# A change to a kernel

A Trainium2 kernel in raw Bass. Each change is traced through the code before it is run; then its result is given, and at the end why.

## The inputs

From the reference program:

~~~python
D_MODEL = 1024
BATCH = 1
SEQ = 256
DEPTH = 2
PLE_DIM = 256
N_EVEN = (DEPTH + 1) // 2
N_ODD = DEPTH // 2
DA_HEADS = 4
DA_HEAD_DIM = 64
DA_V_DIM = 2 * DA_HEAD_DIM
DA_QK_WIDTH = DA_HEADS * 2 * DA_HEAD_DIM
DA_WIDTH = DA_HEADS * DA_V_DIM
HG_HEADS = 4
HG_KDIM = 128
HG_VDIM = 128
HG_KWIDTH = HG_HEADS * HG_KDIM
HG_WIDTH = HG_HEADS * HG_VDIM
HG_CHUNK = 64
DL_HEADS = 16
DL_HEAD_DIM = D_MODEL // DL_HEADS
DL_PAIRS = ((128, 1), (512, 4), (2048, 16))
FFN_DIM = 4 * D_MODEL
ROPE_THETA = 500000.0
ROT_DIM = 64 // 4
ALPHA = (2 * DEPTH) ** 0.25
BETA = (8 * DEPTH) ** -0.25
LN_EPS = 1e-5
Q_BLOCK = 128
GRID_W = 64
CTX_LEN = 256
HEAD_DIM = 64
GLA_HEADS = 4
NA_HEADS = 6
SWA_HEADS = 6
SWA_KV_HEADS = 2
GLA_W = GLA_HEADS * HEAD_DIM
NA_W = NA_HEADS * HEAD_DIM
SWA_W = SWA_HEADS * HEAD_DIM
SWA_KV_W = SWA_KV_HEADS * HEAD_DIM
MIX_WIDTH = GLA_W + NA_W + SWA_W
GLA_RANK = 16
GLA_TAU = 16.0
GLA_CHUNK = 64
NA_KH = 8
NA_KW = 16
NA_QW = 16
NA_CB = NA_KW + NA_QW
def setup_inputs(seed=0):
    out = dict(first_inputs(seed))
    for name, value in second_inputs(seed + 1).items():
        if name != "x":
            out[name + "_2"] = value
    return out
def setup_inputs(seed=0):
    import zlib
    import numpy as np
    out = dict(_drawn_inputs(seed))
    spreads = {}
    factors = {'da_lambda': 8.0,
     'da_subln_g': 8.0,
     'hg_lb_logits': 8.0,
     'hg_norm_g': 8.0,
     'ple_norm_g': 4.135,
     'norm_mix_2': 4.272,
     'norm_ffn_2': 3.006,
     'gla_wa2_f_2': 2.898,
     'gla_norm_2': 8.0,
     'na_rpb_2': 8.0,
     'swa_sink_2': 8.0}
    for name, (base, spread) in spreads.items():
        noise = np.random.default_rng([zlib.crc32(name.encode()), seed]).standard_normal(out[name].shape)
        drawn = base * np.exp(spread * noise) if base else spread * noise
        out[name] = jnp.asarray(drawn.astype(out[name].dtype))
    for name, factor in factors.items():
        out[name] = (out[name] * factor).astype(out[name].dtype)
    return out
~~~

## The kernel

This version passes the check below. Parts that the changes do not touch are left out, as marked.

~~~python
import math
from contextlib import ExitStack
import numpy as np
import concourse.bass as bass
from concourse import mybir
from concourse.alu_op_type import AluOpType as ALU
F32 = mybir.dt.float32
F32R = mybir.dt.float32r
U32 = mybir.dt.uint32
ACT = mybir.ActivationFunctionType
AX = mybir.AxisListType
P = 128
D = 1024
DC = D // P
SEQ = 256
CTX = 256
T2 = CTX + SEQ
NQ = SEQ // P
# ... lines 19 to 21 left out
DFF = 2816
# ... lines 23 to 85 left out
TB = 8
RING, SPLIT = 5, 3
RING_SIDE, SPLIT_SIDE = 2, 2
RING_MOD = 8
MAIN_TILES, MOD_TILES = 410, 96
FFN_PART = 16
DFF_PARTS = [range(0, 8), range(8, 16), range(16, 22)]
# ... lines 93 to 99 stand in the diff
SECOND_CONSTS = ["cos2", "sin2", "rot2", "window", "near"]
LNEXP, EXPTANH = "natural_log_exp_and_others", "exp_and_others"
TABLES = {"exp": (LNEXP, EXPTANH), "ln": (LNEXP,), "tanh": (EXPTANH,), "silu": ("silu_and_others",),
          "sigmoid": ("sigmoid_and_others",)}
BIGNUM = 3.0e38
# ... lines 105 to 110 left out
class Lane:
    def __init__(self, k, eng, lag):
        self.k, self.eng, self.lag = k, eng, lag
        self.clock, self.known, self.parts, self.last = 0.0, {}, [], None
        self.rows_cols = P, P
    def wait_ge(self, signal, mark):
        assert mark.of is signal
        if self.known.get(signal, 0) < mark.n:
            self.eng.wait_ge(signal.sem, mark.n)
            self.known[signal] = mark.n
    def wait_for(self, mark):
        self.wait_ge(mark.of, mark)
    def tick(self, signal, us, *names, by=1, later=0.0):
        self.clock += us
        signal.n += by
        self.last = Mark(signal, signal.n, self.clock + self.lag + later)
        for name in names:
            assert name not in self.k.marks, name
            self.k.marks[name] = self.last
        return signal.sem, by
# ... lines 131 to 136 left out
class Slots:
    def __init__(self, k, ids, state=None, later=(), once=None):
        self.k, self.first, self.later, self.once = k, list(ids), list(later), once
        self.state = {} if state is None else state
    def take(self, lane, name):
        marks = self.k.marks
        def order(i):
            after, turn = self.state.get(i, (None, 0))
            return -1.0 if after is None else marks[after].time if after in marks else math.inf, turn
        while True:
            more = self.once is None or self.once in marks
            ids = self.first + self.later if more else self.first
            at = min(ids, key=order)
            after, _ = self.state.get(at, (None, 0))
            if after is None or after in marks:
                break
            yield [self.state[i][0] for i in ids] + ([] if more else [self.once])
        self.state[at] = name, 1 + max((t for _, t in self.state.values()), default=0)
        if after is not None:
            lane.wait_for((yield after))
        return at
# ... lines 158 to 195 left out
def A_us(n):
    return 0.2 + n / 1200.0
def V_us(n):
    return 0.15 + n / 960.0
def G_us(n):
    return 0.3 + n / 230.0
class Program:
    def __init__(self, nc, ctx, io):
        self.nc, self.io, self.ctx = nc, io, ctx
        self.T, self.A, self.V = Lane(self, nc.tensor, 0.25), Lane(self, nc.scalar, 0.2), Lane(self, nc.vector, 0.12)
        self.G, self.D = Lane(self, nc.gpsimd, 0.2), Lane(self, nc.sync, 0.0)
        self.lanes = [self.T, self.A, self.V, self.G, self.D]
        self.marks, self.bank_of, self.tmp_of, self.sq_of, self.made_in = {}, {}, {}, {}, {}
        self.counter = signal = lambda name: Signal(ctx.enter_context(nc.semaphore(name)))
        self.s_products = signal("products_done")
# ... lines 211 to 215 left out
        self.s_copied, self.s_exps, self.s_squares = signal("products_copied"), signal("exps_done"), signal("squares_done")
        self.s_rstd, self.s_xh, self.s_act = signal("rstd_done"), signal("x_high_done"), signal("scalar_steps")
        self.s_act_bg = signal("scalar_steps_bg")
        self.s_x_done, self.s_xl, self.s_vec = signal("x_done"), signal("x_low_done"), signal("vector_steps")
# ... lines 220 to 229 left out
        self.side = Stream(self, "side", RING_SIDE, SPLIT_SIDE, second_tiles("c", 0) + second_tiles("c", 1))
# ... lines 231 to 245 left out
        self.side.low, self.side.high = (own("low_side", RING_SIDE, TB * P, dt=F32R),
                                         own("high_side", SPLIT_SIDE, TB * P, dt=F32R))
# ... lines 248 to 291 left out
                    self.hidden["ffn", layer] = [sb(s, f"hidden_{n}{layer}", FFN_PART, SEQ, dt=F32R)
                                                 for n in ("high", "low")]
# ... lines 294 to 303 left out
        self.mix = {}
        with ExitStack() as two:
            self.c |= {n: sb(two, "c_" + n, CONST[n].shape[1]) for n in SECOND_CONSTS}
            with ExitStack() as s:
                for layer in range(DEPTH):
                    with ExitStack() as s:
# ... lines 310 to 315 left out
                        with ExitStack() as t:
                            b = lambda n, *shape: sb(t, f"x_{n}{layer}", *shape)
                            m |= late if layer else dict(T=halves(b("scores", 2, 1024)), PT=halves(b("turned", 2, 1024)),
                                                         NB=b("nb", 2, 1024))
# ... lines 320 to 328 left out
            for layer in range(DEPTH):
                m = self.mix["c", layer] = {}
                self.keys_and_values(m, lambda n, *shape: sb(two, f"c_{n}{layer}", *shape))
                m |= dict(end=sb(two, f"c_gla_end{layer}", 4, P))
                if layer == 0:
# ... lines 334 to 341 left out
                                      PT=halves(b("turned", 2, 512)))
                    with ExitStack() as s:
                        self.hidden["c", layer] = [sb(s, f"c_hidden_{n}{layer}", DFF_PART, SEQ, dt=F32R)
                                                   for n in ("high", "low")]
                else:
                    self.recurrence(m, 1, c.small, lambda n, *shape: sb(two, f"c_gla_{n}{layer}", *shape), False)
# ... lines 348 to 354 stand in the diff
    def keys_and_values(self, m, b):
        m |= dict(nk=b("nk", 3, SEQ), sk=b("sk", 1, SEQ), SW=b("swapped", SEQ), V=b("v", 2, 512))
    def recurrence(self, m, n_sets, small, b, outputs=True):
        m |= dict(gk=b("gk", 2, SEQ), z=b("z", 1, SEQ), GV=b("gv", 2, 256), keT=b("keT", 2, P)[:], S=b("state", 3, P)[:])
        m["decay"] = [b(n, SEQ)[:, :] for n in ("log_decay", "sum", "sum_from_end")]
# ... lines 360 to 367 left out
    def tables(self, function):
        if self.loaded not in TABLES[function]:
            self.loaded = TABLES[function][0]
            self.nc.scalar.preload_act_table_set(self.loaded)
            self.A.spend(1.3)
    def add(self, lane, part, rank=0):
        lane.parts.append([part, None, rank])
# ... lines 375 to 404 left out
    for i, half in enumerate((slice(0, DC // 2), slice(DC // 2, DC))):
# ... lines 406 to 427 left out
def sync_tiles(k, st):
    nc, D_ = k.nc, k.D
    n = MAIN_TILES if st.plan is None else len(st.plan)
    if st is k.side:
        D_.wait_for((yield "mod used", MOD_TILES - 1))
# ... lines 433 to 449 left out
def scalar_high(k, st):
    nc, A = k.nc, k.A
    for j in range(MAIN_TILES if st.plan is None else len(st.plan)):
# ... lines 453 to 455 left out
        nc.scalar.copy(st.high[:, j % st.n_split, :], st.ring[:, j % st.n_ring, :]).then_inc(
            *A.tick(st.s_high, A_us(TB * P), (st.name, "high", j)))
def vector_low(k, st):
    nc, V = k.nc, k.V
# ... lines 460 to 473 left out
def products(k, w, names, outs, columns, ks, moving):
    nc, T, st = k.nc, k.T, w.stream
    for i, c in enumerate(ks):
        for key, out, (name, layer, col) in zip(names, outs, columns):
# ... lines 478 to 484 left out
            if c == ks[-1]:
                m.then_inc(*T.tick(k.s_products, 3 * pass_us(n), key, *used))
# ... lines 487 to 496 left out
def product(k, w, key, free, name, layer, col, ks, moving, slots=None, n=SEQ):
    yield from to_begin(k, w, moving(ks[0]))
    b = yield from (slots or w.gemm).take(k.T, free)
    k.bank_of[key] = b
    yield from products(k, w, [key], [k.bank[b][:, 0:n]], [(name, layer, col)], ks, moving)
def rows_product(k, w, keys, frees, name, layer, cols, stationary):
# ... lines 503 to 506 left out
        k.bank_of[key] = yield from w.gemm.take(T, free)
        banks.append(k.bank[k.bank_of[key]])
    for c in range(DC):
        wh, wl, used = yield from weights(k, st, [(name, layer, c, col) for col in cols])
        for i, bank in enumerate(banks):
# ... lines 512 to 517 left out
            if c == DC - 1:
                m.then_inc(*T.tick(k.s_products, 3 * pass_us(n), keys[i], *mine))
# ... lines 520 to 524 left out
def moving_x(k, w, name):
    def get(c):
        k.T.wait_ge(k.s_xl, (yield name(c)))
        return w.XH[:, c, :], w.XL[:, c, :]
    return get
def moving_early(k, tag):
    def get(c):
        k.T.wait_ge(k.s_xl, (yield tag, "early", c))
        return k.early_high[:, c, :], k.early_low[:, c, :]
    return get
def scalar_early(k, w, layer, tag, section, prod):
    nc, A = k.nc, k.A
# ... lines 537 to 539 left out
    for i in range(DC):
        A.wait_ge(k.s_x_done, (yield prod, "added", i))
        if i == 0:
            nc.scalar.copy(k.early_high[:, :, SEQ:EARLY_W], sh).then_inc(
                *A.tick(k.s_xh, 0.25, (tag, "early high", "shift")))
        nc.scalar.activation(k.early_high[:, i, 0:SEQ], w.X[:, i, :], ACT.Copy, scale=w.gs[:, i:i + 1]).then_inc(
            *A.tick(k.s_xh, A_us(SEQ), (tag, "early high", i)))
def vector_early(k, w, layer, tag, section):
    nc, V = k.nc, k.V
    sh = k.mod[:, layer, section:section + DC, w.at].unsqueeze(2).to_broadcast([P, DC, EARLY_W - SEQ])
    V.wait_ge(k.s_xh, (yield tag, "early high", "shift"))
    nc.vector.tensor_tensor(k.early_low[:, :, SEQ:EARLY_W], sh, k.early_high[:, :, SEQ:EARLY_W].bitcast(F32),
                            ALU.subtract).then_inc(*V.tick(k.s_xl, 0.2))
    for i in range(DC):
        V.wait_ge(k.s_xh, (yield tag, "early high", i))
        nc.vector.scalar_tensor_tensor(k.early_low[:, i, 0:SEQ], w.X[:, i, :], w.gs[:, i:i + 1],
                                       k.early_high[:, i, 0:SEQ].bitcast(F32), ALU.mult, ALU.subtract).then_inc(
            *V.tick(k.s_xl, V_us(SEQ), (tag, "early", i)))
def vector_early_copies(k, w, tag, norm, jobs):
    nc, V = k.nc, k.V
    for i, dst in jobs:
        V.wait_ge(k.s_rstd, (yield norm, "rstd"))
        V.wait_ge(k.s_products, (yield tag, "product", i))
# ... lines 563 to 570 stand in the diff
        k.T.wait_ge(k.s_xl, (yield name(c)))
        s = slice(i * P, (i + 1) * P)
        return w.XH[:, c, s], w.XL[:, c, s]
    return get
def x_high(k):
    nc, A, x = k.nc, k.A, k.px
    for i in range(DC):
        A.wait_ge(k.s_xload[i // 4], (yield "x loaded", i // 4))
        nc.scalar.copy(x.XH[:, i, :], x.X[:, i, :]).then_inc(*A.tick(k.s_xh, A_us(SEQ), ("xh", "start", i)))
def x_low(k):
    nc, V, x = k.nc, k.V, k.px
# ... lines 582 to 587 left out
    nc, V = k.nc, k.V
# ... lines 589 to 596 left out
def scalar_setup(k):
    nc, A = k.nc, k.A
# ... lines 599 to 602 left out
    nc.scalar.activation(k.cs[:, :, 0:2], cc.rearrange("p (c s) -> p c s", s=2), ACT.Silu).then_inc(
# ... lines 604 to 608 left out
    for layer in range(DEPTH):
# ... lines 610 to 642 left out
def scalar_modulations(k):
    nc, A = k.nc, k.A
    for layer in range(DEPTH):
        for i in range(MOD_PASSES):
# ... lines 647 to 649 left out
            nc.scalar.copy(k.rows[:, :], k.bank[k.bank_of["rows", layer, i]][:, 0:256]).then_inc(
                *A.tick(k.s_act_bg, A_us(256), ("row", layer, i)))
def vector_modulations(k):
    nc, V = k.nc, k.V
    for layer in range(DEPTH):
        for i in range(MOD_PASSES):
            V.wait_ge(k.s_mod_turned, (yield "mod turned", layer, i))
            bank = k.bank[k.bank_of["mod turned", layer, i]]
            for s in range(2):
                m = k.mod[:, layer, 8 * i:8 * i + 8, s].rearrange("p (j b) -> p j b", b=2)
                turned = bank[:, 0:256].rearrange("p (b j r) -> p j b r", b=2, r=32)[:, :, :, s]
                bias = k.col("b_mod", 48 * layer + 8 * i, 8).rearrange("p (j b) -> p j b", b=2)
                nc.vector.tensor_tensor(m, turned, bias, ALU.add).then_inc(
                    *V.tick(k.s_vec_bg, 0.25, *([("mod", layer, i)] if s else [])))
def rstd(k, mean, out, eps, read, key):
    nc, A = k.nc, k.A
# ... lines 666 to 668 left out
    nc.scalar.activation(out, mean, ACT.Ln, bias=k.c["cols"][:, eps:eps + 1]).then_inc(
        *A.tick(k.s_rstd, A_us(n), read))
    A.wait_ge(k.s_rstd, A.last)
    k.tables("exp")
    nc.scalar.activation(out, out, ACT.Exp, scale=-0.5).then_inc(*A.tick(k.s_rstd, A_us(n), key))
# ... lines 674 to 732 left out
def tensor_turns(k, w, tag, units, banks, Tt):
    nc, T = k.nc, k.T
    for i, u in enumerate(units):
        blocks = blocks_of(u, Tt[i % len(Tt)])
        for j in range(len(u["rows"])):
            T.wait_ge(k.s_scaled, (yield tag, "scaled", i, j))
# ... lines 739 to 751 left out
def tensor_values(k, w, tag, units, banks, PT):
    nc, T = k.nc, k.T
    for one in sets_of(units):
# ... lines 755 to 762 left out
        for kt in range(keys):
            for i in one:
                u, PTi = units[i], PT[i % len(PT)].rearrange("p (a q) -> p a q", q=SEQ)
                k.bank_of[tag, "out", i] = b
                if kt % 2 == 0:
                    T.wait_for((yield tag, "copied", i, kt // 2))
# ... lines 769 to 779 left out
    nc, V = k.nc, k.V
# ... lines 781 to 805 left out
def turned_copies(k, lane, signal, copy, us, tag, u, i, PT, on_scalar):
    for pair in pairs_of(u):
# ... lines 808 to 812 left out
        bank = k.bank[k.bank_of[tag, "turned", i, pair]]
        _, runs = turned_runs(u["blocks"], pair)
        for kt, q0, cols in runs:
            at = (kt % 2) * SEQ + q0
            last = [(tag, "copied", i, pair)] if kt == runs[-1][0] else []
            copy(PT[i % len(PT)][:, kt * SEQ + q0:kt * SEQ + q0 + cols], bank[:, at:at + cols]).then_inc(
                *lane.tick(signal, us(cols), *last))
def vector_normalise(k, w, tag, u, i, Tt):
    nc, V = k.nc, k.V
# ... lines 822 to 837 left out
    if u["diff"]:
        scaled = V.last
        nc.vector.tensor_scalar(rd[:, h:2 * h], rd[:, h:2 * h], k.neglam, None, ALU.mult).then_inc(*V.tick(k.s_vec, 0.15))
        V.wait_ge(k.s_vec, V.last)
        V.wait_ge(k.s_scaled, scaled)
# ... lines 843 to 848 left out
def scalar_attention(k, w, tag, units, Tt, PT):
    nc, A = k.nc, k.A
    n, lag = len(units), len(Tt) // 2
    for step in range(n + lag):
        if step < n:
# ... lines 854 to 863 left out
            if sink is not None:
                k.tables("exp")
                nc.scalar.activation(es[:, 0:j + 1], nm[:, 0:j + 1], ACT.Exp, bias=sink).then_inc(
# ... lines 867 to 869 left out
def scalar_store_high(k, tag, units, high, free):
    nc, A = k.nc, k.A
    for i, u in enumerate(units):
        if u["last"]:
# ... lines 874 to 876 left out
            nc.scalar.copy(high(u["to"]), k.bank[k.bank_of[tag, "out", i]][:, 0:SEQ]).then_inc(
                *A.tick(k.s_xh, A_us(SEQ), (tag, "stored high", i)))
def vector_store_low(k, tag, units, high, low, name):
    nc, V = k.nc, k.V
# ... lines 881 to 887 left out
def tensor_rope(k, w, tag, chunks, rot, source=None):
    nc, T = k.nc, k.T
    for i, dst in chunks:
        T.wait_ge(k.s_copied, (yield source or tag, "copied", i))
# ... lines 892 to 895 left out
        nc.tensor.matmul(k.bank[b][:, 0:SEQ], rot, dst, start=True, stop=True).then_inc(
            *T.tick(k.s_turns, T_us(SEQ, 4), (tag, "turn", i)))
        yield None
def vector_rope(k, w, tag, chunks, cos, sin):
    nc, V = k.nc, k.V
    for i, dst in chunks:
        V.wait_ge(k.s_turns, (yield tag, "turn", i))
        j = yield from w.tmp.take(V, (tag, "rope", i))
        tmp = w.TMP[:, j, :]
        nc.vector.tensor_tensor(tmp, k.bank[k.bank_of[tag, "turn", i]][:, 0:SEQ], sin, ALU.mult).then_inc(
            *V.tick(k.s_vec, V_us(SEQ), (tag, "sin", i)))
        nc.vector.tensor_tensor(dst, dst, cos, ALU.mult).then_inc(*V.tick(k.s_vec, V_us(SEQ)))
        V.wait_ge(k.s_vec, V.last)
        nc.vector.tensor_tensor(dst, dst, tmp, ALU.add).then_inc(*V.tick(k.s_vec, V_us(SEQ), (tag, "rope", i)))
        yield None
def scalar_copies(k, tag, jobs):
    nc, A = k.nc, k.A
    for i, dst, scale, func, after in jobs:
        for name in after:
            A.wait_for((yield name))
        A.wait_ge(k.s_products, (yield tag, "product", i))
        n = dst.shape[1]
        nc.scalar.activation(dst, k.bank[k.bank_of[tag, "product", i]][:, 0:n], func, scale=scale).then_inc(
            *A.tick(k.s_copied, A_us(n), (tag, "copied", i)))
def tensor_rms(k, w, tag, n_parts, n, stat):
    nc, T = k.nc, k.T
    yield tag, "square", n_parts - 1
    for i in range(n_parts):
# ... lines 924 to 927 left out
        nc.tensor.matmul(k.bank[b][:, 0:n], stat, w.SQ[:, k.sq_of[tag, i], 0:n], start=True, stop=True).then_inc(
            *T.tick(k.s_sums, T_us(n, 4), (tag, "sum", i)))
def scalar_rms(k, w, tag, parts, needs, eps, rs):
    nc, A = k.nc, k.A
# ... lines 932 to 942 left out
def vector_rms(k, tag, parts, g, gates, rs, factor=1.0):
    nc, V = k.nc, k.V
    for i, x in enumerate(parts):
        n = math.prod(x.shape[1:])
        V.wait_ge(k.s_rstd, (yield tag, "rstd", i))
# ... lines 948 to 950 left out
        if gates is not None:
            name, gate = gates[i]
            V.wait_ge(k.s_vec, V.last)
            V.wait_for((yield name))
            nc.vector.scalar_tensor_tensor(x, x, factor, gate, ALU.mult, ALU.mult).then_inc(
                *V.tick(k.s_vec, V_us(n), (tag, "normed", i)))
def scalar_mixed(k, tag, parts, high, free):
    nc, A = k.nc, k.A
    for i, x in enumerate(parts):
# ... lines 960 to 962 left out
        nc.scalar.copy(high[i], x).then_inc(*A.tick(k.s_xh, A_us(math.prod(x.shape[1:])), (tag, "high", i)))
def vector_mixed(k, tag, parts, high, low, names):
    nc, V = k.nc, k.V
# ... lines 966 to 969 left out
def vector_residual(k, w, tag, prod, alpha, before, summed):
    nc, V = k.nc, k.V
    rs = w.RS[:, 0, 0:SEQ]
    for i in range(DC):
        V.wait_ge(k.s_products, (yield prod, "product", i))
# ... lines 975 to 977 left out
        nc.vector.scalar_tensor_tensor(x, x, alpha, k.bank[k.bank_of[prod, "product", i]][:, 0:SEQ], ALU.mult,
                                       ALU.add).then_inc(*V.tick(k.s_x_done, V_us(SEQ), (prod, "added", i)))
        if summed and i >= 1:
# ... lines 981 to 984 left out
            nc.vector.tensor_tensor(rs, a, x, ALU.add).then_inc(
# ... lines 986 to 1011 left out
    nc, A = k.nc, k.A
# ... lines 1013 to 1024 left out
    nc, V = k.nc, k.V
# ... lines 1026 to 1078 left out
    nc, A, tag = k.nc, k.A, ("ffn", layer)
# ... lines 1080 to 1082 left out
        k.made_in[tag, i] = w.TMP[:, j, :]
# ... lines 1084 to 1086 left out
    nc, V, tag = k.nc, k.V, ("ffn", layer)
# ... lines 1088 to 1090 left out
        nc.vector.tensor_tensor(t, t, t, ALU.mult).then_inc(*V.tick(k.s_vec, V_us(SEQ), (tag, "made", i)))
def scalar_hidden(k, w, tag, buffers, parts, prod):
    nc, A = k.nc, k.A
# ... lines 1094 to 1102 left out
    nc, V = k.nc, k.V
# ... lines 1104 to 1126 left out
    nc, A = k.nc, k.A
# ... lines 1128 to 1149 left out
def vector_embedding(k, w, layer):
    nc, V = k.nc, k.V
    pT, ph, pl, e = k.p[layer]
    tag, rs = ("ple", layer), w.RS[:, 1, 0:SEQ]
# ... lines 1154 to 1183 left out
    nc, A, tag = k.nc, k.A, ("gate", layer)
# ... lines 1185 to 1191 left out
    nc, V = k.nc, k.V
# ... lines 1193 to 1205 left out
    nc, A, tag = k.nc, k.A, ("gate", layer)
# ... lines 1207 to 1211 left out
    nc, V, tag = k.nc, k.V, ("gate", layer)
# ... lines 1213 to 1217 left out
    nc, A, n = k.nc, k.A, SEQ
# ... lines 1219 to 1223 left out
    A, n = k.A, SEQ
# ... lines 1225 to 1227 left out
    nc, V = k.nc, k.V
# ... lines 1229 to 1247 left out
    nc, A = k.nc, k.A
# ... lines 1249 to 1258 left out
    nc, A = k.nc, k.A
# ... lines 1260 to 1274 left out
    nc, V = k.nc, k.V
# ... lines 1276 to 1313 left out
    nc, A = k.nc, k.A
# ... lines 1315 to 1329 left out
def tensor_hgrn(k, half):
# ... lines 1331 to 1335 left out
    S, V_ = k.hgrn_S, k.HV
# ... lines 1337 to 1388 left out
def vector_hgrn(k, half):
    nc, V = k.nc, k.V
    n_chunks, tag = SEQ // CH, ("hgrn", half)
    (lf, *_), _, _, dc = hgrn_part(k, half)
    AT, S = lf.rearrange("p (a t) -> p a t", t=P), k.hgrn_S
# ... lines 1394 to 1402 left out
    for c in range(n_chunks - 1):
# ... lines 1404 to 1407 left out
        for h in range(2):
            add, state = bs[:, h * P:(h + 1) * P], S[:, 2 * half + h, :, :]
# ... lines 1410 to 1416 left out
        before = V.last
def scalar_hgrn(k, half):
    nc, A = k.nc, k.A
# ... lines 1420 to 1427 left out
    nc, V = k.nc, k.V
# ... lines 1429 to 1435 left out
def vector_modulate(k, w, layer, tag, section, after):
    nc, V = k.nc, k.V
    sh = k.mod[:, layer, section:section + DC, w.at]
    for x in after:
        V.wait_for((yield x))
    V.wait_ge(k.s_vec, (yield tag, "gains"))
    for step in range(DC + 2):
        if step < DC:
            V.wait_ge(k.s_rstd, (yield tag, "rstd"))
            j = k.tmp_of[tag, step] = yield from w.tmp.take(V, (tag, "x", step))
            nc.vector.scalar_tensor_tensor(w.TMP[:, j, :], w.X[:, step, :], w.gs[:, step:step + 1], w.RS[:, 0, 0:SEQ],
                                           ALU.mult, ALU.mult).then_inc(*V.tick(k.s_vec, V_us(SEQ), (tag, "scaled", step)))
        i = step - MODULATE_LAG[w.name]
        if 0 <= i < DC:
            V.wait_ge(k.s_xh, (yield tag, "high", i))
            nc.vector.scalar_tensor_tensor(w.XL[:, i, :], w.TMP[:, k.tmp_of[tag, i], :], sh[:, i:i + 1],
                                           w.XH[:, i, :].bitcast(F32), ALU.add, ALU.subtract).then_inc(
                *V.tick(k.s_xl, V_us(SEQ), (tag, "x", i)))
MODULATE_LAG = {"x": 2, "c": 1}
def scalar_modulate(k, w, layer, tag, section, free):
    nc, A = k.nc, k.A
    sh = k.mod[:, layer, section:section + DC, w.at]
    for name in free:
        A.wait_for((yield name))
    for i in range(DC):
        A.wait_ge(k.s_vec, (yield tag, "scaled", i))
        nc.scalar.activation(w.XH[:, i, :], w.TMP[:, k.tmp_of[tag, i], :], ACT.Identity, bias=sh[:, i:i + 1]).then_inc(
            *A.tick(k.s_xh, A_us(SEQ), (tag, "high", i)))
def vector_gated_residual(k, w, prod, layer, gate, before):
    nc, V = k.nc, k.V
# ... lines 1466 to 1470 left out
        nc.vector.scalar_tensor_tensor(w.X[:, i, :], k.bank[k.bank_of[prod, "product", i]][:, 0:SEQ],
                                       k.mod[:, layer, gate + i, w.at:w.at + 1], w.X[:, i, :], ALU.mult,
                                       ALU.add).then_inc(*V.tick(k.s_x_done, V_us(SEQ), (prod, "added", i)))
        yield None
def scalar_square_sums(k, w, prod, tag):
    nc, A = k.nc, k.A
# ... lines 1477 to 1485 left out
def vector_square_sums(k, w, tag):
    nc, V = k.nc, k.V
    rs = w.RS[:, 0, 0:SEQ]
# ... lines 1489 to 1511 left out
def tensor_gla(k, w, layer):
    nc, T, m_ = k.nc, k.T, k.mix[w.name, layer]
    tag, p = gla_tag(w, layer), ("gla p", w.name, layer)
    z, V_, keT, S = m_["z"], m_["GV"], m_["keT"], m_["S"]
    outputs = has_outputs(w, layer)
    T.wait_ge(k.s_wa2, (yield "wa2 loaded", layer))
    T.wait_for((yield p, "copied", 8))
# ... lines 1519 to 1526 left out
    for i, (d, pair) in enumerate(GLA_UNITS):
# ... lines 1528 to 1554 left out
        for part in range(NQ):
            T.wait_ge(k.s_copied, (yield ("gla V", w.name, layer), "copied", part))
# ... lines 1557 to 1586 left out
        for n, c in enumerate(order):
            if n == 0 and w.name == "c":
                continue
            if n == 0:
                T.wait_ge(k.s_vec, (yield gla_tag(k.pc, layer)(i), "state", CHUNKS - 1))
                state = k.mix["c", layer]["end"][:, i, :]
            else:
                T.wait_ge(k.s_vec, (yield tag(i), "state", n - 1))
                state = S[:, n - 1, :]
# ... lines 1596 to 1602 left out
def vector_gla_decays(k, w, layer):
    nc, V, m_ = k.nc, k.V, k.mix[w.name, layer]
    ch, tag, p = chunked_cols, gla_tag(w, layer), ("gla p", w.name, layer)
    outputs, kT = has_outputs(w, layer), m_["gk"]
    for i, (d, pair) in enumerate(GLA_UNITS):
# ... lines 1608 to 1626 left out
        nc.vector.tensor_tensor(ch(la), ch(b), ch(b)[:, :, edge].to_broadcast([P, CHUNKS, CH]), ALU.subtract).then_inc(
            *V.tick(k.s_vec, V_us(SEQ), (tag(i), "edge")))
        V.wait_for((yield p, "copied", 2 + pair))
# ... lines 1630 to 1641 left out
        V.wait_ge(k.s_copied, (yield p, "copied", pair))
# ... lines 1643 to 1646 left out
def scalar_gla_decays(k, w, layer):
    nc, A, m_ = k.nc, k.A, k.mix[w.name, layer]
    tag, outputs, n_sets = gla_tag(w, layer), has_outputs(w, layer), len(m_["sets"])
    for i, (d, pair) in enumerate(GLA_UNITS):
# ... lines 1651 to 1657 left out
        nc.scalar.activation(la, k.bank[k.bank_of[tag(i), "logits"]][:, 0:SEQ], ACT.Identity,
                             bias=k.col("ba", (layer * 2 + d) * 2 + pair)).then_inc(
# ... lines 1660 to 1665 left out
        nc.scalar.activation(b, b, ACT.Ln, bias=k.c["cols"][:, 2:3]).then_inc(
# ... lines 1667 to 1695 left out
def vector_gla(k, w, layer):
    nc, V, m_ = k.nc, k.V, k.mix[w.name, layer]
    tag, outputs, S = gla_tag(w, layer), has_outputs(w, layer), m_["S"]
    for i, (d, pair) in enumerate(GLA_UNITS):
# ... lines 1700 to 1716 left out
        for n, c in enumerate(steps):
# ... lines 1718 to 1723 left out
            if n == 0 and w.name == "c":
                nc.vector.tensor_copy(to, add).then_inc(*V.tick(k.s_vec, V_us(P), (tag(i), "state", n)))
            else:
                if n == 0:
                    state = k.mix["c", layer]["end"][:, i, :]
                    V.wait_ge(k.s_vec, (yield gla_tag(k.pc, layer)(i), "state", CHUNKS - 1))
                else:
                    state = S[:, n - 1, :]
                    V.wait_ge(k.s_vec, before)
                nc.vector.scalar_tensor_tensor(to, state, one["decay"][:, c:c + 1], add, ALU.mult, ALU.add).then_inc(
                    *V.tick(k.s_vec, V_us(P), (tag(i), "state", n), *last))
            before = V.last
        if outputs and d == 1:
            V.wait_ge(k.s_act, (yield tag(pair), "out"))
            V.wait_ge(k.s_values, (yield tag(i), "sums"))
            dst = o[:, pair, :]
            nc.vector.tensor_tensor(dst, dst, k.bank[k.bank_of[tag(i), "out"]][:, 0:SEQ], ALU.add).then_inc(
                *V.tick(k.s_vec, V_us(SEQ), (tag(i), "out")))
def scalar_gla(k, w, layer):
    nc, A, m_ = k.nc, k.A, k.mix[w.name, layer]
    tag, outputs, keT = gla_tag(w, layer), has_outputs(w, layer), m_["keT"]
    for i, (d, pair) in enumerate(GLA_UNITS):
# ... lines 1746 to 1748 left out
        nc.scalar.copy(keT, k.bank[k.bank_of[tag(i), "turn"]][:, 0:SEQ].rearrange("p (a f) -> p a f", f=P)).then_inc(
            *A.tick(k.s_act, A_us(SEQ), (tag(i), "k turned")))
        if outputs and d == 0:
            A.wait_ge(k.s_values, (yield tag(i), "sums"))
            nc.scalar.copy(m_["o"][:, pair, :], k.bank[k.bank_of[tag(i), "out"]][:, 0:SEQ]).then_inc(
# ... lines 1754 to 1774 left out
def vector_swap(k, w, layer, after):
    nc, V, m_ = k.nc, k.V, k.mix[w.name, layer]
# ... lines 1777 to 1779 left out
    V.wait_ge(k.s_copied, (yield ("att p", w.name, layer), "copied", 21))
# ... lines 1781 to 1783 left out
def mix_units(k, w, layer):
# ... lines 1785 to 1791 left out
    for kind in (1, 0):
        for h in range(6):
# ... lines 1794 to 1796 left out
            if kind == 0:
# ... lines 1798 to 1801 left out
                if near:
                    bias_needs = [("near bias", layer, h), over]
                    bias = [m_["NB"][:, h % 2, qt * 512:(qt + 1) * 512] for qt in range(NQ)]
            else:
# ... lines 1806 to 1813 left out
                bias = [window[:, qt, :] for qt in range(NQ)]
# ... lines 1815 to 1862 left out
    for layer in range(DEPTH):
# ... lines 1864 to 1875 left out
        yield from tensor_ffn(k, w, layer, lambda c, layer=layer: (("ln1", layer), "x", c))
        yield from tensor_embedding(k, w, layer)
        yield from tensor_gate(k, w, layer, lambda c, layer=layer: (("ln2", layer), "x", c))
    for layer in range(DEPTH):
# ... lines 1880 to 1882 left out
    for layer in range(DEPTH):
        yield from tensor_second(k, k.pc, layer)
def tensor_second(k, w, layer):
    T, path = k.T, w.name
    x = lambda c: (("n2", path, layer, "mix"), "x", c)
    early = EARLY.get((path, layer, "mix"), 0)
# ... lines 1889 to 1912 left out
    x = lambda c: (("n2", path, layer, "ffn"), "x", c)
    tag, early = ("swi", path, layer), EARLY.get((path, layer, "ffn"), 0)
    for n, part in enumerate(DFF_PARTS):
        for col in part:
            for name, weight, free in (("gate", "w_gate_2", "silu"), ("up", "w_up_2", "made")):
                if col < early:
                    yield from product(k, w, (tag, name, "product", col), (tag, free, col), weight, layer, col, range(DC),
                                       moving_early(k, ("n2", path, layer, "ffn")), w.early[layer], EARLY_W)
                else:
                    yield from product(k, w, (tag, name, "product", col), (tag, free, col), weight, layer, col, range(DC),
                                       moving_x(k, w, x))
        moving = hidden_parts(k, tag, k.hidden[path, layer], part[0])
        key = ("swiglu", path, layer), n
        for i in range(DC):
# ... lines 1927 to 1974 stand in the diff
                                       ALU.mult).then_inc(*V.tick(k.s_vec, V_us(SEQ), (tag, "silu", i)))
        V.wait_ge(k.s_vec, V.last)
        V.wait_ge(k.s_products, (yield tag, "up", "product", i))
        nc.vector.scalar_tensor_tensor(t, t, 0.5, k.bank[k.bank_of[tag, "up", "product", i]][:, 0:SEQ], ALU.mult,
                                       ALU.mult).then_inc(*V.tick(k.s_vec, V_us(SEQ), (tag, "made", i)))
def scalar_gla_gates(k, w, layer, after):
    nc, A, tag = k.nc, k.A, ("gla p", w.name, layer)
    for i in range(2):
        for name in after:
            A.wait_for((yield name))
        A.wait_ge(k.s_products, (yield tag, "product", 6 + i))
        k.tables("tanh")
        nc.scalar.activation(k.mix[w.name, layer]["gg"][:, i, :], k.bank[k.bank_of[tag, "product", 6 + i]][:, 0:SEQ],
                             ACT.Tanh, scale=0.5).then_inc(*A.tick(k.s_copied, A_us(SEQ), (tag, "tanh", i)))
def vector_gla_gates(k, w, layer):
    nc, V, tag = k.nc, k.V, ("gla p", w.name, layer)
    for i in range(2):
        V.wait_ge(k.s_copied, (yield tag, "tanh", i))
        g = k.mix[w.name, layer]["gg"][:, i, :]
        nc.vector.scalar_tensor_tensor(g, g, 1.0, k.bank[k.bank_of[tag, "product", 6 + i]][:, 0:SEQ], ALU.add,
                                       ALU.mult).then_inc(*V.tick(k.s_vec, V_us(SEQ), (tag, "copied", 6 + i)))
# ... lines 1996 to 2009 left out
    for layer in range(DEPTH):
# ... lines 2011 to 2014 left out
    for layer in range(DEPTH):
        k.marks["wa2 loaded", layer] = G.last
    yield None
def vector_final(k, w):
    nc, V = k.nc, k.V
    for i in range(DC):
        V.wait_ge(k.s_rstd, (yield ("final",), "rstd"))
# ... lines 2022 to 2041 left out
        units.append(dict(after=[], needs=[("ev", "rope", h), ("ev", "rope", 4 + h)], bias_needs=["constants"], scores=sc, diff=True,
                          first=True, last=True, at=slice(0, P), v_needs=[("evV", "copied", i) for i in range(NQ)], to=h,
                          near=None, v=lambda kt, h=h: k.eV[:, kt, h * P:(h + 1) * P]))
# ... lines 2045 to 2054 left out
        units.append(dict(after=[], needs=[("od", "rope", c), ("od", "rope", DC + c)], bias_needs=[("loaded", "dilated")],
                          scores=[(rows, parts)], diff=False, first=h % 2 == 0, last=h % 2 == 1, at=r,
                          v_needs=[("odV", "copied", 2 * (h // 8) + i) for i in range(NQ)], to=c, near=None,
                          v=lambda kt, h=h: k.oV[:, kt, h * HD:(h + 1) * HD]))
    return units
def scalar_da_out(k, units):
    nc, A = k.nc, k.A
    for i, u in enumerate(units):
        A.wait_ge(k.s_values, (yield "da", "values", i))
        nc.scalar.copy(k.da_o[:, i, :], k.bank[k.bank_of["da", "out", i]][:, 0:SEQ]).then_inc(
            *A.tick(k.s_act, A_us(SEQ), ("da", "stored", i)))
def after_first(jobs, names):
    return [(i, dst, scale, func, names) for i, dst, scale, func in jobs]
def load_stream(k, tiles):
    assert tiles >= MAIN_TILES + MOD_TILES
# ... lines 2070 to 2077 left out
class Pace:
    def __init__(self, k, done, plan, late, rank):
        self.k, self.done, self.plan, self.late, self.rank = k, done, plan, late, rank
    def __add__(self, n):
        return Pace(self.k, self.done, self.plan, self.late + n, self.rank + n)
    def __call__(self):
        now, due = self.k.T.clock, 0.0
        for (t0, n0), (t1, n1) in zip(self.plan, self.plan[1:]):
            if now >= t0:
                due = n0 + (n1 - n0) * min(1.0, (now - t0) / (t1 - t0))
        return self.late if self.done() < due else self.rank
MOD_PLAN = [(0, 0), (120, 16), (200, 48), (385, 72), (440, MOD_TILES)]
SIDE_PLAN = [(480, 0), (840, 35), (1300, 94), (1530, 110)]
def emit(k):
    T, A, V, G, D_ = k.T, k.A, k.V, k.G, k.D
    x, c = k.px, k.pc
    k.add(T, tensor_products(k, x), 1)
    mods = Pace(k, lambda: len(k.mod_blocks) / TB, MOD_PLAN, -3, 3)
    side = Pace(k, lambda: len(k.side.blocks) / TB, SIDE_PLAN, -6, 5)
    k.add(T, tensor_modulations(k), mods)
    k.add(T, tensor_contexts(k), side + 1)
    k.add(A, scalar_high(k, k.main), split_ahead(k, k.main, -1, 2))
    k.add(V, vector_low(k, k.main), split_ahead(k, k.main, -1, 2))
    k.add(A, scalar_high(k, k.side), side)
    k.add(V, vector_low(k, k.side), side)
# ... lines 2103 to 2111 left out
    jobs = [(i, dst, QSCALE if i < 4 else 1.0, ACT.Copy) for i, dst in qk]
# ... lines 2113 to 2127 left out
    rs = [x.RS[:, i, :] for i in range(2)]
# ... lines 2129 to 2136 left out
    for half in range(2):
# ... lines 2138 to 2145 left out
        gate = [(("hg", "ready"), k.hg[:, 2 * half:2 * half + 2, :])]
# ... lines 2147 to 2153 left out
    for layer in range(DEPTH):
# ... lines 2155 to 2190 left out
        k.add(V, vector_gate(k, x, layer, lambda i, t=ln2: (t, "biased", i)), 1)
# ... lines 2192 to 2197 left out
    for w, rank in ((x, 0), (c, side)):
# ... lines 2199 to 2211 left out
    assert [x for tile in k.side.plan for x in tile] == k.side.blocks
    k.split = MAIN_TILES
def second(k, w, layer, rank, free):
    A, V = k.A, k.V
    path = w.name
    tag = ("n2", path, layer, "mix")
    after = [(("n2", path, layer - 1, "ffn"), "x", DC - 1)] if layer else []
    k.add(V, vector_gains(k, w, layer, "norm_mix", 0, tag, after), rank + 2)
    if (path, layer, "mix") in EARLY:
# ... lines 2221 to 2223 left out
    k.add(V, vector_modulate(k, w, layer, tag, 0, [("mod", 1, MOD_PASSES - 1)] if path == "c" else []), rank)
# ... lines 2225 to 2228 left out
    tag = ("n2", path, layer, "ffn")
    out = ("out", path, layer)
    k.add(V, vector_gated_residual(k, w, (out, 0), layer, 16, lambda i: []), rank)
    gated(k, w, (out, 1), layer, 16, tag, rank, lambda i: [((out, 0), "added", i)])
    k.add(V, vector_gains(k, w, layer, "norm_ffn", 24, tag, [(("n2", path, layer, "mix"), "x", DC - 1)]), rank + 2)
# ... lines 2234 to 2244 stand in the diff
    k.add(V, vector_hidden(k, w, s, hidden, DFF_PARTS), rank + 1)
    n = len(DFF_PARTS)
    for i in range(n - 1):
        k.add(V, vector_gated_residual(k, w, (prod, i), layer, 40, lambda j: []), rank)
    gated(k, w, (prod, n - 1), layer, 40, ("n2", path, 1, "mix") if layer == 0 else ("final",), rank)
def gated(k, w, prod, layer, gate, tag, rank, before=lambda i: []):
    k.add(k.V, vector_gated_residual(k, w, prod, layer, gate, before), rank)
# ... lines 2252 to 2272 left out
def mixers(k, w, layer, rank):
# ... lines 2274 to 2280 left out
    copies, early = {"gla p": [], "att p": []}, []
# ... lines 2282 to 2318 left out
    rs = [w.RS[:, i, 0:SEQ] for i in range(2)]
# ... lines 2320 to 2404 left out
~~~

## The check

Each version is built for the chip and then run in the instruction-level simulator with its race detector on. The run must end, and the outputs must be finite and agree with the reference within bounds. A version can fail by a data race, a semaphore race, a deadlock, NaN or inf, wrong values, a read of memory that it has not written, or a refusal by the build. The simulator fills memory that was never written with NaN and refuses most reads of bytes that still belong to an earlier tile.

## Change 1, to the kernel above

~~~diff
--- before.py
+++ after.py
@@ -93,7 +93,7 @@
 DFF_PART = 8
 ODD_SLOTS = 4
 X_PART = 10496
-EARLY = {("x", 0, "ffn"): 2, ("x", 1, "mix"): 3, ("x", 1, "ffn"): 2}
+EARLY = {("x", 1, "mix"): 3, ("x", 1, "ffn"): DFF // P}
 EARLY_W = SEQ + 2
 GLOBAL_CONSTS = ["ident", "meanD", "mean64", "before", "after", "cols"]
 ROPE_CONSTS = ["cos1", "sin1", "rot1", "mean128"]
@@ -348,7 +348,7 @@
         self.bank = [ctx.enter_context(nc.psum_tensor(f"bank{i}", [P, 512], F32)) for i in range(8)]
         state = {}
         x.gemm, x.banks, x.wide = (Slots(self, ids, state) for ids in ((0, 1), (5, 6, 7), (5, 6, 7, 0, 1)))
-        x.early = [Slots(self, ids, state) for ids in ((0, 1, 5, 6), (2, 3, 4, 5, 6))]
+        x.early = [Slots(self, ids, state) for ids in ((0, 1, 5, 6), range(7))]
         x.attention = [Slots(self, ids, state, (0, 1), (("att V", "x", layer), "product", NQ - 1))
                        for layer, ids in enumerate(((5, 6, 7), range(2, 8)))]
         c.gemm = c.banks = c.wide = Slots(self, (2, 3, 4), state)
@@ -563,8 +563,8 @@
         bank = k.bank[k.bank_of[tag, "product", i]]
         nc.vector.tensor_tensor(dst, bank[:, 0:SEQ], w.RS[:, 0, 0:SEQ], ALU.mult).then_inc(*V.tick(k.s_vec, V_us(SEQ)))
         V.wait_ge(k.s_vec, V.last)
-        nc.vector.tensor_scalar(dst, dst, bank[:, SEQ:SEQ + 1], None, ALU.add).then_inc(
-            *V.tick(k.s_vec, 0.3, (tag, "copied", i)))
+        nc.vector.tensor_tensor(dst, dst, bank[:, SEQ:SEQ + 1].to_broadcast([P, SEQ]), ALU.add).then_inc(
+            *V.tick(k.s_vec, V_us(SEQ), (tag, "copied", i)))
         yield None
 def stationary_x(k, w, name):
     def get(c, i):
@@ -1927,48 +1927,59 @@
             yield from product(k, w, (key, "product", i), (key, "added", i), "w_down_2", layer, i, part, moving)
 def scalar_silu(k, w, layer):
     nc, A, tag = k.nc, k.A, ("swi", w.name, layer)
-    for i in range(EARLY.get((w.name, layer, "ffn"), 0)):
-        half, made = early_places(w, i)
-        k.made_in[tag, i] = made
-        A.wait_ge(k.s_vec, (yield tag, "silu", i))
-        k.tables("tanh")
-        nc.scalar.activation(made, half, ACT.Tanh).then_inc(*A.tick(k.s_copied, A_us(SEQ), (tag, "tanh", i)))
-    for i in range(EARLY.get((w.name, layer, "ffn"), 0), DFF // P):
+    for i in range(DFF // P):
         A.wait_ge(k.s_products, (yield tag, "gate", "product", i))
         j = yield from w.tmp.take(A, (tag, "hidden", i))
         k.made_in[tag, i] = w.TMP[:, j, :]
         k.tables("tanh")
         nc.scalar.activation(w.TMP[:, j, :], k.bank[k.bank_of[tag, "gate", "product", i]][:, 0:SEQ], ACT.Tanh,
                              scale=0.5).then_inc(*A.tick(k.s_copied, A_us(SEQ), (tag, "tanh", i)))
-def early_places(w, i):
-    return w.RS[:, 1, i * SEQ:(i + 1) * SEQ], w.SQ[:, i, SEQ:2 * SEQ]
-def vector_early_gated(k, w, layer):
+def shift_of(w, i, side):
+    return w.SQ[:, 1, SEQ + 2 * i + side:SEQ + 2 * i + side + 1]
+def scalar_early_silu(k, w, layer):
+    nc, A, tag = k.nc, k.A, ("swi", w.name, layer)
+    for i in range(EARLY[w.name, layer, "ffn"]):
+        for side, name in enumerate(("gate", "up")):
+            A.wait_ge(k.s_products, (yield tag, name, "product", i))
+            bank = k.bank[k.bank_of[tag, name, "product", i]]
+            nc.scalar.copy(shift_of(w, i, side), bank[:, SEQ:SEQ + 1]).then_inc(
+                *A.tick(k.s_copied, 0.22, (tag, name, "shift", i)))
+            if side == 0:
+                A.wait_ge(k.s_vec, (yield tag, "gate scaled", i))
+                A.wait_ge(k.s_copied, (yield tag, name, "shift", i))
+                t = k.made_in[tag, i]
+                k.tables("silu")
+                nc.scalar.activation(t, t, ACT.Silu, bias=shift_of(w, i, side)).then_inc(
+                    *A.tick(k.s_copied, A_us(SEQ), (tag, "silu", i)))
+def vector_early_gate(k, w, layer):
     nc, V, tag = k.nc, k.V, ("swi", w.name, layer)
-    rs = w.RS[:, 0, 0:SEQ]
     for i in range(EARLY[w.name, layer, "ffn"]):
-        half, made = early_places(w, i)
         V.wait_ge(k.s_rstd, (yield ("n2", w.name, layer, "ffn"), "rstd"))
         V.wait_ge(k.s_products, (yield tag, "gate", "product", i))
-        bank = k.bank[k.bank_of[tag, "gate", "product", i]]
-        nc.vector.tensor_tensor(half, bank[:, 0:SEQ], rs, ALU.mult).then_inc(*V.tick(k.s_vec, V_us(SEQ)))
-        V.wait_ge(k.s_vec, V.last)
-        nc.vector.tensor_scalar(half, half, bank[:, SEQ:SEQ + 1], 0.5, ALU.add, ALU.mult).then_inc(
-            *V.tick(k.s_vec, 0.3, (tag, "silu", i)))
+        t = k.made_in[tag, i] = w.TMP[:, (yield from w.tmp.take(V, (tag, "hidden", i))), :]
+        nc.vector.tensor_tensor(t, k.bank[k.bank_of[tag, "gate", "product", i]][:, 0:SEQ], w.RS[:, 0, 0:SEQ],
+                                ALU.mult).then_inc(*V.tick(k.s_vec, V_us(SEQ), (tag, "gate scaled", i)))
         yield None
-        V.wait_ge(k.s_copied, (yield tag, "tanh", i))
-        V.wait_ge(k.s_vec, (yield tag, "silu", i))
-        nc.vector.scalar_tensor_tensor(made, made, 1.0, half, ALU.add, ALU.mult).then_inc(*V.tick(k.s_vec, V_us(SEQ)))
-        V.wait_ge(k.s_vec, V.last)
+def vector_early_up(k, w, layer):
+    nc, V, tag = k.nc, k.V, ("swi", w.name, layer)
+    for i in range(EARLY[w.name, layer, "ffn"]):
+        up = w.RS[:, 1, i % 2 * SEQ:(i % 2 + 1) * SEQ]
+        V.wait_ge(k.s_rstd, (yield ("n2", w.name, layer, "ffn"), "rstd"))
         V.wait_ge(k.s_products, (yield tag, "up", "product", i))
-        bank = k.bank[k.bank_of[tag, "up", "product", i]]
-        nc.vector.tensor_tensor(half, bank[:, 0:SEQ], rs, ALU.mult).then_inc(*V.tick(k.s_vec, V_us(SEQ)))
-        V.wait_ge(k.s_vec, V.last)
-        nc.vector.scalar_tensor_tensor(made, half, bank[:, SEQ:SEQ + 1], made, ALU.add, ALU.mult).then_inc(
+        if i >= 2:
+            V.wait_ge(k.s_vec, (yield tag, "made", i - 2))
+        nc.vector.tensor_tensor(up, k.bank[k.bank_of[tag, "up", "product", i]][:, 0:SEQ], w.RS[:, 0, 0:SEQ],
+                                ALU.mult).then_inc(*V.tick(k.s_vec, V_us(SEQ), (tag, "up scaled", i)))
+        V.wait_ge(k.s_vec, (yield tag, "up scaled", i))
+        V.wait_ge(k.s_copied, (yield tag, "up", "shift", i))
+        V.wait_ge(k.s_copied, (yield tag, "silu", i))
+        t = k.made_in[tag, i]
+        nc.vector.scalar_tensor_tensor(t, up, shift_of(w, i, 1), t, ALU.add, ALU.mult).then_inc(
             *V.tick(k.s_vec, V_us(SEQ), (tag, "made", i)))
         yield None
 def vector_gated(k, w, layer):
     nc, V, tag = k.nc, k.V, ("swi", w.name, layer)
-    for i in range(EARLY.get((w.name, layer, "ffn"), 0), DFF // P):
+    for i in range(DFF // P):
         V.wait_ge(k.s_copied, (yield tag, "tanh", i))
         t = k.made_in[tag, i]
         nc.vector.scalar_tensor_tensor(t, t, 1.0, k.bank[k.bank_of[tag, "gate", "product", i]][:, 0:SEQ], ALU.add,
@@ -2234,11 +2245,14 @@
     if (path, layer, "ffn") in EARLY:
         k.add(A, scalar_early(k, w, layer, tag, 24, (out, 1)), rank)
         k.add(V, vector_early(k, w, layer, tag, 24), rank)
-        k.add(V, vector_early_gated(k, w, layer), rank)
-    k.add(V, vector_modulate(k, w, layer, tag, 24, []), rank)
-    k.add(A, scalar_modulate(k, w, layer, tag, 24, []), rank)
-    k.add(A, scalar_silu(k, w, layer), rank + 1)
-    k.add(V, vector_gated(k, w, layer), rank + 1)
+        k.add(A, scalar_early_silu(k, w, layer), rank + 1)
+        k.add(V, vector_early_gate(k, w, layer), rank + 1)
+        k.add(V, vector_early_up(k, w, layer), rank + 1)
+    else:
+        k.add(V, vector_modulate(k, w, layer, tag, 24, []), rank)
+        k.add(A, scalar_modulate(k, w, layer, tag, 24, []), rank)
+        k.add(A, scalar_silu(k, w, layer), rank + 1)
+        k.add(V, vector_gated(k, w, layer), rank + 1)
     s, hidden = ("swi", path, layer), k.hidden[path, layer]
     prod = ("swiglu", path, layer)
     k.add(A, scalar_hidden(k, w, s, hidden, DFF_PARTS, prod), rank + 1)
~~~

### Trace

1. The diff, in order.
   - `EARLY` loses `("x", 0, "ffn")`, and `("x", 1, "ffn")` grows from 2 to `DFF // P` = 2816/128 = 22.
   - `x.early[1]` goes from banks 2..6 to 0..6.
   - `vector_early_copies` adds the PSUM column 256 as a broadcast tensor instead of a pointer scalar.
   - `scalar_silu` and `vector_gated` run from 0. `early_places` and `vector_early_gated` go. `shift_of`, `scalar_early_silu`, `vector_early_gate` and `vector_early_up` come, using `TMP`, `RS[:, 0]`, `RS[:, 1]`, `SQ[:, 1, 256..]`, `s_copied` and `s_vec`.
   - `second` runs either the early functions or modulate + silu + gated.

2. `EARLY` membership. For x layer 0 the `else` adds modulate, so `(("n2","x",0,"ffn"),"x",c)` exists. `moving_x` needs it for all 22 columns, and the layer 1 gains wait on its `DC - 1`. For x layer 1 no modulate runs, so no `"x"` mark exists. The printed readers are `moving_x`, taken only when `col < early` is false (never, since the last col is 21 < 22), and `after`, which names `layer - 1` = 0. For c, `EARLY.get` gives 0 and the `else` runs. Lines 537 to 539 and 2252 to 2272 are left out, so their waits cannot be checked.

3. Banks. `Slots` does `list(ids)`, so `range(7)` is legal, and the state dictionary is shared. Can early products take every bank before the norm's sums get one? Sums use `x.banks` = 5, 6, 7 by the printed pools, and bank 7 is outside 0..6. The first seven products (gate 0, up 0, ... gate 3) may fill 0..6. `take` then yields until `(tag,"silu",col)` or `(tag,"made",col)` is marked; these need only rstd, whose sum has bank 7. Down products take 0 or 1 after the same marks. No cycle shows, and every emitted wait names a mark already emitted.

4. `to_broadcast` in `vector_early_copies`: `[P,1]` becomes `[P,256]`, with one PSUM input beside SBUF `dst`. One PSUM tensor input is what the Trainium skill's PSUM page permits VectorE. The preceding `V.wait_ge(k.s_vec, V.last)` stays. Closed.

5. Gate path at i = 0, 1, 21. V waits rstd and the gate product, takes a TMP slot freed by an earlier mark, and writes t = bank[0:256] * rstd, marking `"gate scaled"` on `s_vec`. A waits the product, copies bank column 256 to `shift_of(w, i, 0)`, waits `"gate scaled"`, waits its own shift mark on `s_copied`, then reads `made_in` and writes Silu(t + shift) in place. The key is set before the mark, so it exists. `k.tables("silu")` is immediately before the activation with no yield between. Bias is `[P,1]` in SBUF. Silu replaces the tanh form, and the 0.5 goes with it: silu(g) is the same value.

6. Freeing the gate bank: `"silu"` follows both A's shift read and V's scaled read, since A waits on the latter. So T's next write into the bank is ordered after both.

7. Up path. Slot i % 2 in `RS[:, 1]`: i = 0 columns 0..255, i = 1 columns 256..511, i = 2 waits `"made"` 0, which read columns 0..255; i = 21 waits `"made"` 19. V waits `"up scaled"`, then `"up","shift"` and `"silu"` on `s_copied`, then writes t = (up + shift) * t. The up bank is released by `"made"`, which follows A's shift read and V's scaled read. `t` is read after A's Silu. Signals match the asserted `mark.of`: shift and silu are A's ticks of `s_copied`, the scaled ones V's of `s_vec`.

8. `shift_of` columns run from 256 to 256 + 42 + 1 = 299 in slot 1; the removed code used `SQ[:, 1, 256:512]`, so the space exists. Are these overwritten while live? Norm squares use 0:256 by `0:SEQ` shapes. A 512-wide mixer rms square could cover them, but it precedes the out projection, which precedes the gate product that A waits for; the Trainium skill states that matmuls complete in program order, so T's read of SQ has ended.

9. `RS[:, 0]` must hold rstd until up 21 is scaled. The next writer is `scalar_square_sums` for `("final",)`, which follows the `"added"` marks of `(prod, 2)`, whose down products need hidden columns 16..21 and so `"made"` 21. Closed. `(prod, 0)` and `(prod, 1)` change `w.X` earlier, but `early_high` and `early_low` are already made copies: part 0's hidden needed products over all eight chunks of both.

10. TMP holding: V takes `(tag,"hidden",i)`, where the old `scalar_silu` took the same name on A. The releasing mark is that of `scalar_hidden`/`vector_hidden`, whose lines are left out but whose names are unchanged. Columns 0 and 1 formerly lay in SQ; now they take TMP slots like columns 2..21 did, and are released under the same name. Order of release is by column, so no new wait cycle.

11. Gate bank, read by two engines: A's copy of column 256 and V's product of columns 0..255 both wait only on the product (V also on rstd and on the mark that frees its TMP slot). Nothing orders them by a wait of one read on the other, and the same holds for the up bank. Is this a fault? It is a read against a read of one memory, so no value depends on order. The Trainium skill does say two engines reading one bank and quadrant at once raise a collision on the chip. The check names a data race detector in the simulator; whether it counts two reads of a bank is not shown. In the printed passing code, tanh and its consumer read the gate bank in order, so that gives no precedent either way.

12. Timing at step 11: in steady state A and V may both wake on the same product mark, so overlap is likely if reads are counted. On values alone it is harmless.

13. Legality and space: the operands are fp32, with one PSUM input each, and no new buffers are allocated. Product width 258 fits the 512-column bank.

14. Weighing: writes, releases, name order and buffer lifetimes all close. The riskiest new access is the unordered pair of reads of one PSUM bank, a read against a read; writes to that bank are closed by A's wait on `"gate scaled"` before `"silu"`, and by V's wait on `"shift"` before `"made"`. The forecast is a pass, with a bank conflict as the main alternative.

Verdict before the run: it passes the check (chance of passing: 64 in 100).

### Result

The version failed with a data race.

~~~text
PsumBankConflict: PSUM bank conflict (core 0): Activation READ(bank6) and the earlier DVE READ(bank6) both use PSUM bank 6, partitions 0-31, and nothing orders them: the earlier instruction is DVE instruction #2195 and engine Activation is only synchronized with DVE instructions through #2193.
Prior Instruction I-22655 : DVE TensorTensor out=[dt.float32@RSx_set+512:[[1024, 128], [1, 256]]] in=[dt.float32@bank6_set:[[512, 128], [1, 256]], dt.float32@RSx_set:[[1024, 128], [1, 256]]] op=AluOpType.mult  update:S[vector_steps]++1
Current Instruction I-22685 : ACT TensorCopy out=[dt.float32@SQx_set+769:[[1024, 128], [1, 1]]] in=[dt.float32@bank6_set+256:[[512, 128], [1, 1]]]  update:S[products_copied]++1
~~~

## Trying a fix

Step 11 found it: bank6 is read by DVE into `RSx_set+512`, `up` at i = 0, and by Activation into `SQx_set+769`, `shift_of(w, 0, 1)`, unordered. V must wait for the shift mark before scaling; `vector_early_gate` has the same slip.

~~~diff
--- before.py
+++ after.py
@@ -1957,4 +1957,5 @@
         V.wait_ge(k.s_rstd, (yield ("n2", w.name, layer, "ffn"), "rstd"))
         V.wait_ge(k.s_products, (yield tag, "gate", "product", i))
+        V.wait_ge(k.s_copied, (yield tag, "gate", "shift", i))
         t = k.made_in[tag, i] = w.TMP[:, (yield from w.tmp.take(V, (tag, "hidden", i))), :]
         nc.vector.tensor_tensor(t, k.bank[k.bank_of[tag, "gate", "product", i]][:, 0:SEQ], w.RS[:, 0, 0:SEQ],
@@ -1967,4 +1968,5 @@
         V.wait_ge(k.s_rstd, (yield ("n2", w.name, layer, "ffn"), "rstd"))
         V.wait_ge(k.s_products, (yield tag, "up", "product", i))
+        V.wait_ge(k.s_copied, (yield tag, "up", "shift", i))
         if i >= 2:
             V.wait_ge(k.s_vec, (yield tag, "made", i - 2))
@@ -1972,5 +1974,4 @@
                                 ALU.mult).then_inc(*V.tick(k.s_vec, V_us(SEQ), (tag, "up scaled", i)))
         V.wait_ge(k.s_vec, (yield tag, "up scaled", i))
-        V.wait_ge(k.s_copied, (yield tag, "up", "shift", i))
         V.wait_ge(k.s_copied, (yield tag, "silu", i))
         t = k.made_in[tag, i]
~~~

Both scaled reads now follow Activation's read of column 256, for gate and up alike. The shift copies wait on products and on earlier columns' steps, never on the scaled read of their own bank, so no wait cycle arises. The bank releases stay ordered after both reads. What remains is a second fault that the stop at up 0 hid, in left-out lines or in values over 22 columns. Chance of passing: 82 in 100.

The patched version passed the check.

The passing run confirms the order added between the two reads, though no hunk was tested alone and the patched version was not run on a chip. This cures the fault. The forecast's "earlier columns' steps" is too narrow: the up shift also follows the same column's wait on `"gate scaled"` and its `Silu`. The up multiply therefore can no longer overlap that `Silu`.

## Why change 1 failed

The rule is the check's, in the message: two engines that use one PSUM bank in the same 32-partition quadrant must be ordered, reads included, even at disjoint columns. The Trainium skill's PSUM page reports the same for the chip: such ScalarE and VectorE reads, overlapping in time, raise `PSUM_COLLISION` and mostly return wrong data. Before the change, `vector_early_gated` made both reads on VectorE, behind one another.

The trace in hindsight. Step 11 found the pair in both banks and wrote "Nothing orders them", then set it aside as "a read against a read of one memory, so no value depends on order". That does not hold on the chip, where the PSUM page that the step cited reports wrong data for colliding reads. What the step left open, "whether it counts two reads of a bank is not shown", the message settles: the simulator counts them.

The step's remark on tanh and its consumer is true, but the nearer precedent was the code that the change removed. `vector_early_gated` read `bank[:, 0:SEQ]` and `bank[:, SEQ:SEQ + 1]` of each product on one engine; the change moved the column read to ScalarE.

Step 12, "On values alone it is harmless", is false for the same reason. Step 14 closed only the writes to the bank and kept the read pair as an alternative to a forecast pass. Steps 5 to 7 had listed the waits, so the missing order could be read from them.

To carry over. When a change puts two accesses of one PSUM bank and 32-partition quadrant on different engines, check that a wait or a chain of waits orders the accesses themselves, even if both are reads at disjoint columns. A shared wait on the matmul, or a wait placed after the second access, does not.
